# A change to a kernel

A Trainium2 kernel in raw Bass. Each change is traced through the code before it is run; then its result is given, and at the end why.

## The inputs

From the reference program:

~~~python
D_MODEL = 1024
BATCH = 1
SEQ = 512
DEPTH = 2
GRID_W = 64
CHUNK = 128
EPS = 1e-6
MIX_WIDTH = D_MODEL
RET_HEADS = 8
RET_DH = (MIX_WIDTH // 2) // RET_HEADS
RET_WIDTH = RET_HEADS * RET_DH
ROPE_BASE = 10000.0
NA_HEADS = 8
NA_DH = (MIX_WIDTH // 2) // NA_HEADS
NA_WIDTH = NA_HEADS * NA_DH
NA_WIN_R = 8
NA_WIN_C = 16
NA_QBLK = 16
AB_IN_DIM = 4 * RET_WIDTH + 3 * NA_WIDTH
SSD_INNER = 2 * D_MODEL
SSD_HEADDIM = 64
SSD_HEADS = SSD_INNER // SSD_HEADDIM
SSD_GROUPS = 4
SSD_HPG = SSD_HEADS // SSD_GROUPS
SSD_STATE = 128
SSD_CONV = 5
SSD_XBC = SSD_INNER + 2 * SSD_GROUPS * SSD_STATE
SSD_IN_DIM = SSD_INNER + SSD_XBC + 2 * SSD_HEADS
FFN_DIM = 2816
FFN_CONV = 3
N_EVEN = (DEPTH + 1) // 2
N_ODD = DEPTH // 2
CHUNK_2 = 64
N_MIXERS = 4
N_A = len(range(0, DEPTH, N_MIXERS))
N_B = len(range(1, DEPTH, N_MIXERS))
N_C = len(range(2, DEPTH, N_MIXERS))
N_D = len(range(3, DEPTH, N_MIXERS))
Q_BLOCK = 128
MLA_HEADS = 16
MLA_NOPE = 64
MLA_ROPE = 32
MLA_V = 64
def setup_inputs(seed=0):
    out = dict(first_inputs(seed))
    for name, value in second_inputs(seed + 1).items():
        if name != "x":
            out[name + "_2"] = value
    return out
def setup_inputs(seed=0):
    import zlib
    import numpy as np
    out = dict(_drawn_inputs(seed))
    spreads = {}
    factors = {'c_conv_b': 2.952,
     'norm_mix_2': 6.07,
     'norm_ffn_2': 3.682,
     'mla_q_norm_2': 8.0,
     'mla_kv_norm_2': 8.0,
     'mla_q_gain_2': 8.0,
     'mla_k_gain_2': 8.0,
     'mlstm_head_norm_2': 8.0}
    for name, (base, spread) in spreads.items():
        noise = np.random.default_rng([zlib.crc32(name.encode()), seed]).standard_normal(out[name].shape)
        drawn = base * np.exp(spread * noise) if base else spread * noise
        out[name] = __import__('jax').numpy.asarray(drawn.astype(out[name].dtype))
    for name, factor in factors.items():
        out[name] = (out[name] * factor).astype(out[name].dtype)
    return out
~~~

## The kernel

This version passes the check below. Parts that the changes do not touch are left out, as marked.

~~~python
import math
from contextlib import ExitStack
import numpy as np
import concourse.bass as bass
from concourse import mybir
F32 = mybir.dt.float32
F32R = mybir.dt.float32r
ALU = mybir.AluOpType
ACT = mybir.ActivationFunctionType
AX = mybir.AxisListType
P = 128
SEQ = 512
# ... lines 13 to 17 left out
BLOCK = 8 * P
# ... lines 19 to 42 left out
FIRST = {}
_at = 0
for _name, _n in STREAM:
    FIRST[_name] = _at
# ... lines 47 to 97 left out
class At:
    def __init__(self, base, r=None, step=4):
        self.base, self.r, self.step = base, r, step
    def __add__(self, k):
        return At(self.base + k, self.r, self.step)
    def half(self):
        return At(self.base // 2, self.r, self.step // 2)
    def quarter(self):
        return At(self.base // 4, self.r, self.step // 4)
    def value(self, mult=1, plus=0):
        b = self.base * mult + plus
        return b if self.r is None else self.r * (self.step * mult) + b
# ... lines 110 to 118 left out
def build(nc, A, stop=None):
    with ExitStack() as ctx:
        sems = {}
        def sem(name):
            if name not in sems:
                sems[name] = ctx.enter_context(nc.semaphore(name))
            return sems[name]
# ... lines 126 to 128 left out
        def place(name, n, dt=F32, at=None):
            if at is None:
                at = top[0]
                top[0] += (n + 7) // 8 * 8
            assert at + n <= words, (name, at, n, words)
            return nc.alloc_sbuf_tensor_at(name, [P, n], dt, offset=base_byte + 4 * at), at
        xT, _ = place("xT", KT * SEQ)
        wraw, w_at = place("wraw", 4 * BLOCK)
        wlo, _ = place("wlo", 4 * BLOCK, F32R, at=w_at)
        whi, _ = place("whi", 4 * BLOCK, F32R)
# ... lines 139 to 143 left out
        rstd, _ = place("rstd", SEQ)
# ... lines 145 to 150 left out
        over_hn, _ = place("over_hn", 2 * KT * SEQ, at=hn_at)
        cq_parts, _ = place("cq_parts", 6 * SEQ, F32R, at=m_at)
        over_a, _ = place("over_a", 4 * SEQ, at=a_at)
        quarter_lo, _ = place("quarter_lo", 7 * QUARTER, F32R, at=arena_at + MLP_TILES * SEQ + 4 * 2 * QUARTER)
        odd_lo, _ = place("odd_lo", QUARTER, F32R, at=sq_at + QUARTER)
        tok_hi, _ = place("tok_hi", 4 * 2 * QUARTER, F32R, at=arena_at + MLP_TILES * SEQ)
        tok_lo, _ = place("tok_lo", 4 * 2 * QUARTER, F32R, at=m_at)
# ... lines 158 to 172 left out
        def xt(m):
            return xT[:, m * SEQ:(m + 1) * SEQ]
        def mt(m):
            return mT[:, m * SEQ:(m + 1) * SEQ]
        def table_map(kind, at):
            out = {}
            for n, w in TABLES[kind]:
                out[n] = at
                at += w
# ... lines 182 to 204 left out
        def sp_load(sp, i):
            slot = i.base % 4
            sp.dma_start(wraw[:, slot * BLOCK:(slot + 1) * BLOCK],
                         A["w"][bass.ds(i.value(), 1), :, :] if i.r is not None else A["w"][i.base:i.base + 1])\
                .then_inc(sem(f"w_loaded{slot}"), 16)
# ... lines 210 to 278 left out
        def act_split(act, i):
            if i.base >= NBLOCKS:
                return
            slot = i.base % 4
            act.wait_ge(sem(f"w_loaded{slot}"), i.quarter().value(16, 16))
            act.activation(whi[:, slot * BLOCK:(slot + 1) * BLOCK], wraw[:, slot * BLOCK:(slot + 1) * BLOCK],
                           ACT.Copy).then_inc(sem("w_hi"), 1)
        def act_split_quarter(act, i, q):
            at = i % 4 * BLOCK + q * 2 * P
            act.wait_ge(sem(f"w_loaded{i % 4}"), i // 4 * 16 + 16)
            ins = act.activation(whi[:, at:at + 2 * P], wraw[:, at:at + 2 * P], ACT.Copy)
            if q == 3:
                ins.then_inc(sem("w_hi"), 1)
        def dve_split_quarter(dve, i, q):
            at = i % 4 * BLOCK + q * 2 * P
            dve.wait_ge(sem("w_hi"), i + 1)
            ins = dve.tensor_tensor(wlo[:, at:at + 2 * P], wraw[:, at:at + 2 * P], whi[:, at:at + 2 * P], ALU.subtract)
            if q == 3:
                ins.then_inc(sem("w_lo"), 1)
        def dve_split(dve, i):
            if i.base >= NBLOCKS:
                return
            slot = i.base % 4
# ... lines 302 to 310 stand in the diff
                ins.then_inc(sem("w_lo"), 1)
        def low_home(i):
            for f in range(2):
                n = i.base - FIRST[f"mlp_up{f}"] - PLAIN + 2
                if i.r is None and n in (0, 1):
                    return quarter_lo[:, 2 * n * QUARTER:(2 * n + 2) * QUARTER]
            at = i.base % 4 * BLOCK
            return wlo[:, at:at + BLOCK]
        def w_parts(i, c, n=P):
            at = (i.base % 4) * BLOCK + c
            return whi[:, at:at + n], low_home(i)[:, c:c + n]
        def three(pe, out, w, a, start, stop):
            (wh, wl), (ah, al) = w, a
# ... lines 324 to 332 left out
                  ("mix2", 0), ("ffn2", 0), ("mix2", 8), ("ffn2", 8)]
        POSTED = (1, 2, 3, 4)
        def act_rsqrt(act, src, dst, scale, eps, done, lo=0, hi=P, power=-0.5):
            act_order(act, act.activation(dst, src, ACT.Ln, bias=const(eps, lo, hi), scale=scale))
            act.activation(dst, dst, ACT.Exp, scale=power).then_inc(sem(done), 1)
        X_PIECES = (0, 2, 4)
        def act_norm(act, n):
            g, g0 = NORM_G[n]
            for m in range(KT):
                if n == 0:
                    if m == 0:
                        act.wait_ge(sem("moved0"), 32)
                    elif m in X_PIECES:
# ... lines 346 to 361 stand in the diff
                if m == 5 and n > 4:
                    act_split(act, At(FIRST[UP_OF[n]] + 2))
        def act_square(act, m):
            act.activation(mt(m), xt(m), ACT.Square).then_inc(sem("norm_sq"), 1)
        def dve_low(dve, n, m):
            g, g0 = NORM_G[n]
            dve.wait_ge(sem("norm_hi"), 8 * n + m + 1)
            dve.scalar_tensor_tensor(out=hn_parts(m)[1], in0=xt(m), scalar=col(g, g0 + m), in1=hn_parts(m)[0],
                                     op0=ALU.mult, op1=ALU.subtract).then_inc(sem("hn_ready"), 1)
        def dve_norm_sum(dve, n, lo, hi):
            for m in range(lo, hi):
                dve.wait_ge(sem("norm_sq"), 8 * n + m + 1)
                ins = dve.tensor_tensor(mt(0), mt(0), mt(m), ALU.add)
# ... lines 375 to 378 left out
        def pe_norm_sum(pe, n):
# ... lines 380 to 382 left out
            pe.matmul(bank[4][:, :], ones, mt(0), start=True, stop=True).then_inc(sem("norm_sum"), 1)
        def act_norm_rstd(act, n, power=-0.5):
            act.wait_ge(sem("norm_sum"), n + 1)
            act_rsqrt(act, bank[4][:, :], rstd[:, :], 1.0 / DM, EPS, "norm_rstd", power=power)
        def act_first_split(act, name, norm):
            if norm == 0:
                act_split(act, At(FIRST[name] + 2))
            if norm not in POSTED:
                for m in range(KT):
                    act_square(act, m)
            act_split(act, At(FIRST[name] + 3))
            act_norm_rstd(act, norm)
        def dve_first_split(dve, name, norm):
            if norm in POSTED:
                dve_norm_sum(dve, norm, 1, 3)
                dve_split(dve, At(FIRST[name] + 3))
                dve_norm_sum(dve, norm, 3, KT)
                return
            dve_split(dve, At(FIRST[name] + 2))
            dve_norm_sum(dve, norm, 1, KT)
# ... lines 403 to 414 left out
        def act_next(act, name, m):
            n = AHEAD.get(name, next_block)(m)
            if n is not None:
                act_split(act, (n if m.r is not None else At(n)) + FIRST[name])
# ... lines 419 to 422 left out
        def dve_scaled(dve, name, m, norm, out, done, scale=None, view=None, hi=P):
            wait_up(dve, name, m)
            if m.base == 0:
                dve.wait_ge(sem("norm_rstd"), norm + 1)
            src, by = bank[m.base % 4][0:hi, :], rstd[0:hi, :]
# ... lines 428 to 434 left out
        def pe_up(pe, name, norm, segments, between=None):
            b0 = FIRST[name]
            first = 3 if norm in POSTED else 2
            pe_up_first(pe, b0, norm, (0, 0, 1) if norm in POSTED else (0, 3) if norm else (0, 2))
# ... lines 439 to 441 left out
            for lo, hi, read, more in segments:
# ... lines 443 to 445 left out
                for m in tiles(pe, max(lo, first), hi):
# ... lines 447 to 450 left out
                    for k in range(KT):
                        mm = three(pe, bank[m.base % 4][:, :], w_parts(i, k * P), hn_parts(k), k == 0, k == KT - 1)
                        if m.r is None and m.base == first and k == (1 if norm in POSTED else 3):
                            pe_norm_sum(pe, norm)
# ... lines 455 to 457 left out
        def pe_up_first(pe, b0, norm, lags):
            def weights(b):
                pe.wait_ge(sem("w_lo"), b0 + b + 1 + extra(b0))
            for s in range(KT + max(lags[-1], 1)):
                for b, lag in enumerate(lags):
                    if lag:
                        continue
                    if s < KT:
                        if s == 0:
                            weights(b)
                        if b == 0:
                            pe.wait_ge(sem("norm_hi"), 8 * norm + s + 1)
                        (wh, wl), high = w_parts(At(b0 + b), s * P), hn_parts(s)[0]
                        pe.matmul(bank[b][:, :], wh, high, start=s == 0, stop=False)
                        pe.matmul(bank[b][:, :], wl, high, start=False, stop=False)
                for b, lag in enumerate(lags):
                    k = s - max(lag, 1)
                    if not 0 <= k < KT:
                        continue
                    if b == 0:
                        pe.wait_ge(sem("hn_ready"), 8 * norm + k + 1)
                    if lag:
# ... lines 480 to 486 stand in the diff
                                       stop=k == KT - 1)
                    if k == KT - 1:
                        mm.then_inc(sem("w_used"), 1)
        TOKENS = "tokens"
        def pe_tokens(pe, name, lo, read):
            for i in range(4):
                b = FIRST[name] + lo + i
                pe.wait_ge(sem("w_lo"), b + 1 + extra(FIRST[name]))
                for t in range(NT):
                    if i == 0:
                        pe.wait_ge(sem(read), lo - 3 + t)
                    for x in range(2):
                        k = 2 * i + x
                        a = [part[:, t * P:(t + 1) * P] for part in hn_parts(k)]
# ... lines 501 to 504 left out
        def pe_columns(pe, n, out):
            pe.wait_ge(sem("norm_rstd"), n + 1)
            for t in range(NT):
                mm = pe.transpose(out[:, t:t + 1], rstd[0:1, t * P:(t + 1) * P], ident[0:1, 0:1])
# ... lines 509 to 522 left out
        def act_high(act, name, k):
# ... lines 524 to 528 left out
            act.activation(ahi[:, c:c + SEQ], src(k), ACT.Copy).then_inc(sem("a_hi"), 1)
# ... lines 530 to 533 left out
        def split_at(name, K, k):
            return k.r is not None or {"c_out": 2, "ml_out": 1}.get(name, 0) <= k.base < K - 1
        def act_down(act, name, K, begun):
            b0 = FIRST[name]
            for lo, hi in ((0, 4), (4, K - 2), (K - 2, K)):
                for k in tiles(act, lo, hi):
                    if lo or k.base >= begun:
                        act_high(act, name, k)
                    if split_at(name, K, k):
                        act_split(act, k + (b0 + 2))
        def dve_down(dve, name, K, begun):
            b0 = FIRST[name]
            for lo, hi in ((0, 4), (4, K - 2), (K - 2, K)):
                for k in tiles(dve, lo, hi):
                    if lo or k.base >= begun:
                        dve_low_part(dve, name, k)
                    if name == "c_out" and (k.r is not None or k.base < K - 2):
                        dve_gained(dve, k + 2)
                    if split_at(name, K, k):
# ... lines 553 to 555 left out
        def pe_down(pe, name, K, d, free):
            b0 = FIRST[name]
            order = BANKS_FREED.get(name, (4, 5, 6, 7, 0, 1, 2, 3))
            def part(k, m):
# ... lines 560 to 562 left out
            last = K - 1 if d < 4 else K - 2
            for lo, hi in ((2, last),) if name in FIRST_ROWS else ((0, 1), (1, last)):
                for k in tiles(pe, lo, hi):
                    pe.wait_ge(sem("a_lo"), k.value(1, A0[name] + 1))
                    pe.wait_ge(sem("w_lo"), k.value(1, b0 + 1 + extra(b0)))
                    for m in order if lo == 0 else range(KT):
                        if lo == 0:
                            free(pe, m)
                        mm = part(k, m)
                    mm.then_inc(sem("w_used"), 1)
            skew = K - 1 - last
            for s in range(KT + 2 * skew):
# ... lines 575 to 578 left out
                if skew and s < KT:
                    mm = part(At(K - 2), s)
                    if s == KT - 1:
                        mm.then_inc(sem("w_used"), 1)
                if s >= 2 * skew:
                    m = s - 2 * skew
                    part(At(K - 1), m).then_inc(sem("down_done" if m < KT - 1 else "w_used"), 1)
# ... lines 586 to 608 left out
        def wait_down(eng, name, K, d, m):
            if m < KT - 1:
                eng.wait_ge(sem("down_done"), 7 * d + m + 1)
            else:
                eng.wait_ge(sem("w_used"), FIRST[name] + K + extra(FIRST[name]))
        HALF = SEQ // 2
        HALVES = (0, HALF)
        def post_squares(c):
            return bank[c // HALF][:, c:c + HALF]
        def post_sq(m):
            return over_hn[:, m * SEQ:(m + 1) * SEQ]
        def act_post(act, name, K, d):
            act_split(act, At(FIRST[name] + K + 1))
# ... lines 622 to 628 stand in the diff
        def pe_post(pe, d):
            for c in HALVES:
                pe.wait_ge(sem("post_scaled"), 2 * d + (2 if c else 1))
                for m in (KT - 2, 0, KT - 1):
                    if m == 0:
                        pe.wait_ge(sem("post_added"), d + 1)
                    else:
                        pe.wait_ge(sem("post_sq"), 8 * d + m + 1)
                    mm = pe.matmul(post_squares(c), ones, post_sq(m)[:, c:c + HALF], start=m == KT - 2, stop=m == KT - 1)
                mm.then_inc(sem("post_sum"), 1)
            pe.wait_ge(sem("post_rstd"), 2 * d + 1)
            pe_busy(pe, bank[0], 5)
# ... lines 641 to 646 stand in the diff
            dve.tensor_scalar(mt(0), bank[0][:, :], col(g, g0), None, ALU.mult).then_inc(sem("post_scaled"), 1)
            dve.wait_ge(sem("post_scaled"), 2 * d + 1)
            for m in range(1, KT - 2):
                dve.wait_ge(sem("post_sq"), 8 * d + m + 1)
                ins = dve.tensor_tensor(post_sq(0), post_sq(0), post_sq(m), ALU.add)
                if m < KT - 3:
                    dve_order(dve, ins)
# ... lines 654 to 675 stand in the diff
                                             op0=ALU.mult, op1=ALU.mult).then_inc(sem("post_unit"), 1)
                dve_low(dve, d + 1, m - 2)
# ... lines 678 to 684 stand in the diff
                if m < KT:
                    wait_down(dve, name, K, d, m)
                    dve.tensor_tensor(xt(m), xt(m), bank[m][:, :], ALU.add).then_inc(sem("x_ready"), 1)
                if m >= 1 and d < 7:
                    dve_low(dve, d + 1, m - 1)
                if m == 3:
                    dve_split(dve, At(FIRST[name] + K + 1))
        D_OF = {"ab_out": (0, 8), "down0": (1, 22), "c_out": (2, 16), "down1": (3, 22),
                "mla_o": (4, 8), "mlp_down0": (5, 32), "ml_out": (6, 8), "mlp_down1": (7, 32)}
        A0 = {}
        taken = 0
        for name_, (_, k_) in D_OF.items():
            A0[name_] = taken
# ... lines 698 to 721 left out
        def dve_ffn_up(dve, f):
            b0 = FIRST[f"up{f}"]
            for lo, hi in ((0, 4), (4, 40), (40, 44)):
                for m in tiles(dve, lo, hi):
# ... lines 726 to 738 left out
                    dve.scalar_tensor_tensor(out=c[:, 1:SEQ], in0=u[:, 0:SEQ - 1], scalar=col("fw", m + 132 * f),
                                             in1=c[:, 1:SEQ], op0=ALU.mult, op1=ALU.add).then_inc(sem("ffn_left"), 1)
                    dve.wait_ge(sem("ffn_left"), m.value(1, 44 * f + 1))
                    dve.scalar_tensor_tensor(out=c[:, 0:SEQ - 1], in0=u[:, 1:SEQ], scalar=col("fw", m + (132 * f + 88)),
                                             in1=c[:, 0:SEQ - 1], op0=ALU.mult, op1=ALU.add).then_inc(sem("ffn_conv"), 1)
# ... lines 744 to 748 left out
        def pe_ffn_up(pe, f, norm):
            pe_up(pe, f"up{f}", norm, [(2, 4, None, 0), (4, 44, "ffn_u", 44 * f - 3)])
# ... lines 751 to 794 left out
        def block_raw(f, n, q):
            i = first_pair(f) + 2 * n + (q in ("a21", "a22"))
            a = i % 4 * BLOCK + (q in ("a12", "a22")) * QUARTER
            return wraw[:, a:a + QUARTER]
        def wait_block(eng, f, n, second):
            i = first_pair(f) + 2 * n + second
            eng.wait_ge(sem(f"w_loaded{i % 4}"), i // 4 * 16 + 16)
        def quarter_hi(f, q, n):
            freed, half = {"a11": (4, 0), "s1": (4, 1), "a12": (5, 0), "s2": (5, 1), "s3": (2, 0), "s4": (2, 1),
                           "a22": (3, n % 2)}[q]
            a = (FIRST[f"mlp_up{f}"] + freed) % 4 * BLOCK + half * QUARTER
            return whi[:, a:a + QUARTER]
# ... lines 807 to 825 left out
        def pool_pairs(pool, f):
# ... lines 827 to 833 left out
            for m in range(MLP_TILES):
                pool.wait_ge(sem("mlp_hidden"), relu_done(f, m))
                pool.tensor_tensor(tile(m), tile(m), rstd[:, :], ALU.mult).then_inc(sem("sum_pool"), 1)
        def act_mlp_up(act, f):
            name, norm = f"mlp_up{f}", 5 + 2 * f
            g, g0 = NORM_G[norm]
# ... lines 840 to 842 left out
            def token_high(t):
# ... lines 844 to 847 left out
                act.activation(tok_hi[:, token(t)], mT[:, token(t)], ACT.Copy).then_inc(sem("sum_copied"), 1)
            def high(q, n):
# ... lines 850 to 859 left out
                act.activation(quarter_hi(f, q, n), src, ACT.Copy).then_inc(sem("w_hi"), 1)
            def copy_z(n):
# ... lines 862 to 866 left out
                act.activation(pair_bank(n, "z"), pair_bank(n, "x"), ACT.Copy).then_inc(sem("sum_copied"), 1)
# ... lines 868 to 879 left out
            def copy_w(n):
# ... lines 881 to 883 left out
                act.activation(w_copy(n), pair_bank(n, "w"), ACT.Copy).then_inc(sem("sum_copied"), 1)
            for m in range(PLAIN):
                if m == 0:
                    for j in range(KT):
                        act_square(act, j)
                    act_split(act, At(FIRST[name] + 3))
                    for j in range(4):
                        ins = act.activation(over_a[:, j * SEQ:(j + 1) * SEQ], xt(j), ACT.Copy, scale=col(g, g0 + j))
                    ins.then_inc(sem("sum_copied"), 1)
                    act_norm_rstd(act, norm, -1.0)
# ... lines 894 to 909 left out
            for n in range(PAIRS):
# ... lines 911 to 927 left out
                else:
                    act_split(act, At(FIRST[f"mlp_down{f}"]))
# ... lines 930 to 939 left out
            act_split(act, At(FIRST[f"mlp_down{f}"] + 1))
# ... lines 941 to 946 left out
        def dve_mlp_up(dve, f):
            name, norm = f"mlp_up{f}", 5 + 2 * f
            g, g0 = NORM_G[norm]
            def tokens(t):
# ... lines 951 to 955 left out
                if t == "t4":
                    dve.wait_ge(sem("sum_dve"), summed(f, "t2"))
                    dve.wait_ge(sem("norm_sum"), norm + 1)
                for j in range(4):
                    less = over_a[:, j * SEQ + HALF_N:(j + 1) * SEQ] if t == "t3" else mT[:, token("t1" if t == "t2" else "t2", j)]
                    ins = dve.scalar_tensor_tensor(out=mT[:, token(t, j)], in0=xt(4 + j)[:, half], scalar=col(g, g0 + 4 + j),
# ... lines 962 to 969 left out
            def block_sum(q, n):
# ... lines 971 to 979 left out
                a, b, op = {"s1": (block_raw(f, n, "a21"), block_raw(f, n, "a22"), ALU.add),
# ... lines 981 to 984 left out
            def low(q, n):
                dve.wait_ge(sem("w_hi"), split(f, q, n))
                src = sum_raw(q) if q in SUM_AT else block_raw(f, n, q)
                dve.tensor_tensor(quarter_low(q, n), src, quarter_hi(f, q, n), ALU.subtract).then_inc(sem("w_lo"), 1)
            def sum_w(n):
                dve.wait_ge(sem("w_used"), used(f, "s2", n))
                dve.wait_ge(sem("sum_copied"), w_copied(f, n))
                dve.tensor_tensor(pair_bank(n, "w"), pair_bank(n, "z"), w_copy(n), ALU.add).then_inc(sem("sum_dve"), 1)
            def sum_c(n):
                dve.wait_ge(sem("w_used"), used(f, "s3", n))
                dve.tensor_tensor(pair_tile(n, 1, 1), pair_bank(n, "z"), w_copy(n), ALU.add).then_inc(sem("sum_dve"), 1)
            for m in range(PLAIN):
                if m == 0:
                    dve_first_split(dve, name, norm)
# ... lines 999 to 1054 left out
        def pe_mlp_up(pe, f, norm):
            pe_up(pe, f"mlp_up{f}", norm, [(2, 4, None, 0), (4, PLAIN, "mlp_relu", 32 * f - 3)])
# ... lines 1057 to 1098 left out
        def dve_softplus(dve, k, y, t, stages=(0, 1, 2, 3)):
# ... lines 1100 to 1103 left out
            if 1 in stages:
                dve.wait_ge(sem("sp_exp"), k + 1)
                dve.tensor_scalar(w, u, 1.0, None, ALU.add).then_inc(sem("sp_w"), 1)
# ... lines 1107 to 1113 left out
            if 3 in stages:
                dve_order(dve, dve.tensor_tensor(l, l, c, ALU.add))
                dve.scalar_tensor_tensor(out=y, in0=y, scalar=0.0, in1=l, op0=ALU.max, op1=ALU.add)\
# ... lines 1117 to 1143 left out
        def pe_softmax(pe, n0, items, soft, turned, turn_banks, first, before, hook, begun, part=None, turn_ahead=False):
            N = len(items)
            lo, hi = part or (0, N + 3)
            def turn(n):
# ... lines 1148 to 1151 left out
                for e in range(2):
                    pe.wait_ge(sem("item_normed"), 2 * (n0 + n) + e + 1)
                    out, at = turn_at(turn_banks, n, e, w)
                    for c in range(0, w, P):
                        mm = pe.transpose(out[:, at + c:at + c + P], soft(n, e)[:, c:c + P], ident)
# ... lines 1157 to 1180 left out
        def act_softmax(act, n0, items, soft, turned, turn_banks, hook, part=None):
            N = len(items)
            lo, hi = part or (0, N + 3)
            for n in range(lo, hi):
                if 0 <= n - 2 < N:
# ... lines 1186 to 1190 left out
                    if 2 * w <= SEQ:
                        ins = act.activation(turned(m)[:, 0:2 * w], bank[turn_banks(m)[0]][:, 0:2 * w], ACT.Copy)
                    else:
                        for e in range(2):
                            ins = act.activation(turned(m)[:, e * w:e * w + w], bank[turn_banks(m)[e]][:, 0:w], ACT.Copy)
# ... lines 1196 to 1203 left out
        def dve_softmax(dve, n0, items, soft, ready, hook, part=None):
            N = len(items)
            lo, hi = part or (0, N + 1)
            for n in range(lo, hi):
                if n < N:
# ... lines 1209 to 1213 left out
                    for e in range(2):
                        dve.wait_ge(sem("item_scored"), 2 * (n0 + n) + (2 if it["shared"] else e + 1))
                        ins = dve.tensor_tensor_reduce(out=soft(n, e)[:, 0:w], in0=it["score"][e], in1=it["bias"][e],
                                                       scale=1.0, scalar=NEG, op0=ALU.add, op1=ALU.max,
# ... lines 1218 to 1324 left out
        def act_turn_values(act):
            for i in range(4):
                act.wait_ge(sem("na_banked"), i + 1)
                act.activation(vs_na[:, 2 * i * SEQ:(2 * i + 1) * SEQ], bank[6 + i % 2][:, :], ACT.Copy)\
# ... lines 1329 to 1332 left out
        def dve_rotary(dve, n, parts=(0, 1, 2)):
# ... lines 1334 to 1342 left out
            if 2 in parts:
                dve.wait_ge(sem("rot_sin"), n + 1)
                dve.tensor_tensor(x, x, t, ALU.add).then_inc(sem("rot_done"), 1)
# ... lines 1346 to 1429 left out
        def act_retention(act):
            for j in range(4):
# ... lines 1432 to 1439 left out
                act.activation(tile(RV + j), bank[2 + j % 2][:, :], ACT.Copy).then_inc(sem("ret_out"), 1)
# ... lines 1441 to 1453 left out
        def gn_dve(dve, n):
            for j, s in gn_steps(n):
                y = tile(RV + j)
                if s == 3:
                    dve.wait_ge(sem("gn_rstd"), j + 1)
                    dve.wait_ge(sem("ret_gate"), j + 1)
                    dve_order(dve, dve.tensor_tensor(y, y, rstd[:, :], ALU.mult))
                    dve.scalar_tensor_tensor(out=y, in0=y, scalar=col("gn_g", j), in1=tile(RG + j), op0=ALU.mult,
                                             op1=ALU.mult).then_inc(sem("gn_done"), 1)
        def gn_act(act, n):
            for j, s in gn_steps(n):
                if s == 0:
                    act.wait_ge(sem("gn_mean"), j + 1)
                    act.activation(tile(RV + j), bank[4][:, :], ACT.Copy).then_inc(sem("gn_centered"), 1)
                if s == 2:
# ... lines 1469 to 1471 left out
                    act_rsqrt(act, bank[4][:, :], rstd[:, :], 1.0, EPS, "gn_rstd")
# ... lines 1473 to 1502 left out
        def na_collect(act, n):
            if n % 4 == 3:
                j = n // 4
                act.wait_ge(sem("item_valued"), n + 1)
                act.activation(tile(NV + j).rearrange("p (r c) -> p c r", r=ROWS),
                               bank[6 + j % 2][:, :].rearrange("p (c r) -> p c r", r=ROWS), ACT.Copy)\
                    .then_inc(sem("na_out"), 1)
        def pool_na_tables(pool):
# ... lines 1511 to 1519 left out
            for h in range(8):
                if h in (4, 6):
                    pool.wait_ge(sem("ret_scored"), 8 * (h // 2))
                for v, shift in enumerate((16, 8, 0)):
                    a = NA_BIAS + h * RPB_READ + shift * 15
                    pool.tensor_tensor(wide(na_table(h, v), [8, SPAN], [1, ROWS]),
                                       wide(arena[:, a:a + 1], [15, SPAN], [1, ROWS]),
                                       wide(ab["namask"][:, v * 256:v * 256 + 1], [8, SPAN], [1, ROWS]), ALU.add)\
# ... lines 1528 to 1536 left out
        def pe_na(pe, part):
# ... lines 1538 to 1544 left out
            pe_softmax(pe, 0, NA_ITEMS, na_soft, na_turned, na_turn_banks, na_first, na_before, hook, 0, part, turn_ahead=True)
        def act_na(act, part):
# ... lines 1547 to 1552 left out
            act_softmax(act, 0, NA_ITEMS, na_soft, na_turned, na_turn_banks, hook, part)
        def dve_na(dve, part):
# ... lines 1555 to 1562 left out
            dve_softmax(dve, 0, NA_ITEMS, na_soft, ready, hook, part)
# ... lines 1564 to 1623 left out
        def ssd_th(j):
            return mt(6 + j % 2)
# ... lines 1626 to 1643 left out
        def act_c_up(act):
# ... lines 1645 to 1648 left out
            for lo, hi in C_SPANS:
                for m in c_tiles(act, lo, hi):
# ... lines 1651 to 1663 left out
                    if lo == 9 and m.base == 12:
                        act.wait_ge(sem("gates_turned"), 3)
                        act.activation(bias_s, bank[7][:, 0:256], ACT.Copy).then_inc(sem("gates_small"), 1)
# ... lines 1667 to 1672 left out
        def dve_c_up(dve):
            def taps(m, between=None):
                c, u = cbuf(m), ubuf(m)
                dve.wait_ge(sem("c_center"), m.value())
                for i, (tap, s) in enumerate(((1, -1), (0, -2), (3, 1), (4, 2))):
# ... lines 1678 to 1680 left out
                    dve.scalar_tensor_tensor(out=o, in0=a, scalar=col("cw", m + (24 * tap - 1)), in1=o, op0=ALU.mult,
                                             op1=ALU.add).then_inc(sem("c_conv" if i == 3 else "c_tap"), 1)
# ... lines 1683 to 1706 left out
        def dve_z(dve, j):
# ... lines 1708 to 1710 left out
            dve.tensor_tensor(ssd_z(j), bank[5][:, :], rstd[:, :], ALU.mult).then_inc(sem("ssd_z"), 1)
        def dve_dt(dve, m):
            if m == 0:
                dve.wait_ge(sem("c_read"), 1)
                dve_order(dve, dve.tensor_scalar(ssd_dt, ssd_dt, col("dtb", 0, 0, 64), None, ALU.add))
# ... lines 1716 to 1727 left out
        def act_dt(act, m):
# ... lines 1729 to 1736 left out
            if m == 7:
                act.wait_ge(sem("gates_turned"), 1)
                act.activation(la_s, bank[5][:, 0:256], ACT.Copy).then_inc(sem("gates_small"), 1)
            if m == 9:
                act.wait_ge(sem("gates_turned"), 2)
                act.activation(ssd_cs[0:32, :], bank[6][0:32, :], ACT.Copy).then_inc(sem("cs_row"), 1)
                act.activation(ssd_cs[32:64, :], bank[6][32:64, :], ACT.Copy, scale=-1.0).then_inc(sem("cs_row"), 1)
# ... lines 1744 to 1768 left out
        def pool_decays(pool):
            pool.wait_ge(sem("cs_row"), 2)
            pool.dma_start(A["cs"], ssd_cs).then_inc(sem("rows_stored"), 16)
            def raised(h):
# ... lines 1773 to 1777 left out
                for d, out in enumerate((ssd_raised(h), ssd_back(h))):
                    ins = pool.tensor_tensor(out.rearrange("p (t j) -> p t j", t=NT),
                                             ssd_row(h, d).rearrange("p (t j) -> p t j", t=NT),
                                             wide(ssd_bias(h, 0, d), [64, NT], [0, P]), ALU.add)
# ... lines 1782 to 1790 left out
            def added(j):
# ... lines 1792 to 1794 left out
                if j % 4:
                    pool.tensor_tensor(ssd_squares(1), ssd_squares(1), ssd_squares(0), ALU.add).then_inc(sem("squares_added"), 1)
# ... lines 1797 to 1877 left out
        def act_copy_x(act, g, i):
# ... lines 1879 to 1881 left out
            act.activation(ssd_x(3 - i), bank[4][:, :], ACT.Copy).then_inc(sem("ssd_x"), 1)
        def act_ssd(act):
# ... lines 1884 to 1912 left out
            for q in range(64):
                if q % 4 == 0:
                    act_split(act, At(Z0 + q // 4 + 3))
# ... lines 1916 to 1930 left out
            act_split(act, At(FIRST["c_out"] + 3))
# ... lines 1932 to 1937 left out
        def dve_ssd(dve):
            def skip(j):
                y = tile(XC + j)
                dve.wait_ge(sem("ssd_valued"), 4 * (j + 1))
                dve.scalar_tensor_tensor(out=y, in0=y, scalar=col("dskip", j), in1=bank[6 + j % 2][:, :], op0=ALU.mult,
                                         op1=ALU.add).then_inc(sem("ssd_y"), 1)
# ... lines 1944 to 2009 left out
        def mla_rq(j):
            return sq[:, 0:SEQ] if j % 2 == 0 else rstd[:, :]
# ... lines 2012 to 2021 left out
        latent_rstd = mt(6), mt(7)
# ... lines 2023 to 2026 left out
        def latent_sq(m):
            return mt(7) if m == 2 else sq[:, (m % 3 % 2) * SEQ:(m % 3 % 2 + 1) * SEQ]
# ... lines 2029 to 2060 left out
        def act_latent_high(act, i):
            a, b, _, n = RMS[i]
            for m in range(a, b):
                act.wait_ge(sem("mla_hn"), m + 1)
                act.activation(latent_parts(m)[0], tile(32 + m), ACT.Copy).then_inc(sem("mla_hi"), 1)
# ... lines 2066 to 2084 left out
        def dve_rope_key(dve, stage):
# ... lines 2086 to 2090 left out
            else:
                dve_rotate(dve, krope(), 1, "krope")
                dve.wait_ge(sem("krope"), 3)
                dve.tensor_tensor(krope(), krope(), mla_sin(1), ALU.add).then_inc(sem("krope"), 1)
# ... lines 2095 to 2118 left out
        def pe_mla_proj(pe):
# ... lines 2120 to 2129 left out
            def project(i):
# ... lines 2131 to 2138 left out
                for k in range(kt):
                    if UNITS[i][0] == "v":
                        t = UNITS[i][1] % NT * P
                        w, a = [part[:, t:t + P] for part in latent_parts(k0 + k)], w_parts(At(b), k * SEQ, SEQ)
# ... lines 2143 to 2177 left out
        def act_mla_proj(act):
# ... lines 2179 to 2182 left out
            def read(i):
# ... lines 2184 to 2186 left out
                if kind == "rope":
                    act.activation(q_rope(j), src[:, :], ACT.Copy, scale=col("qgr")).then_inc(sem("rope_read"), 1)
# ... lines 2189 to 2192 left out
                elif kind == "q":
                    act.activation(q_plain(j), src[:, :], ACT.Copy, scale=col("qgn"))
# ... lines 2195 to 2197 left out
                else:
                    a = j % NT * DM + j // NT * SEQ
                    act.activation(vs_mla[:, a:a + SEQ], src[:, :], ACT.Copy).then_inc(sem("proj_read"), 1)
# ... lines 2201 to 2205 left out
            for i in range(len(UNITS) + 2):
                if i < len(UNITS):
                    read(i)
                if i in MLA_SPLITS:
                    act_split(act, mla_split(i))
# ... lines 2211 to 2214 left out
                if i == 13:
# ... lines 2216 to 2218 left out
                    act.activation(q_minus, q_scale, ACT.Copy, scale=-1.0).then_inc(sem("q_scaled"), 1)
# ... lines 2220 to 2225 left out
        def pool_mla(pool):
            for s in range(16):
# ... lines 2228 to 2233 left out
                pool.tensor_tensor(pair_squares(s), pair_squares(s), other, ALU.add).then_inc(sem("pair_sq"), 1)
# ... lines 2235 to 2246 left out
        def dve_mla_proj(dve):
            def rope(g):
# ... lines 2249 to 2253 left out
                dve.tensor_tensor(q_turned_rope(g), q_rope(g), mla_sin(i), ALU.add).then_inc(sem("q_built"), 1)
# ... lines 2255 to 2284 left out
        def mla_collect(act, j):
            act.wait_ge(sem("item_valued"), len(NA_ITEMS) + j // 2 * 8 + 7 + j % 2)
            act.activation(over_hn[:, j * SEQ:(j + 1) * SEQ], bank[4 + j % 2][:, :], ACT.Copy).then_inc(sem("mla_out"), 1)
        def pe_mla_step(pe, s):
# ... lines 2289 to 2311 left out
            def turn(n):
# ... lines 2313 to 2320 left out
                for e in range(2):
                    pe.wait_ge(sem("item_normed"), 2 * (n0 + n) + e + 1)
                    out, at = turn_at(mla_turn_banks, n, e, w)
# ... lines 2324 to 2509 left out
        def dve_ml_weights(dve):
# ... lines 2511 to 2513 left out
            dve.tensor_tensor(w_s.rearrange("p (t g) -> p t g", t=NT), cv, gv, ALU.add).then_inc(sem("ml_w"), 1)
# ... lines 2515 to 2535 left out
        def act_ml_gates(act, m):
# ... lines 2537 to 2544 left out
            if m == 6:
                for i, dst in enumerate((g_s, f_s)):
                    act.wait_ge(sem("gates_turned"), i + 1 + 3)
                    act.activation(dst, bank[4 + i][:, 0:144], ACT.Copy).then_inc(sem("gates_small"), 1)
            if m == 7:
                act.wait_ge(sem("gates_turned"), 3 + 3)
                act.activation(ml_c, bank[6][0:NGATE, :], ACT.Copy, scale=-1.0).then_inc(sem("ml_c"), 1)
            if m == 8:
                act.wait_ge(sem("gates_turned"), 4 + 3)
                act.activation(c_s, bank[7][:, 0:144], ACT.Copy, scale=-1.0).then_inc(sem("gates_small"), 1)
        def pool_ml(pool):
# ... lines 2556 to 2573 left out
            def squares(h):
                pool.wait_ge(sem("group_sq"), 2 * h + 2 + 16)
                pool.tensor_tensor(sq[:, 0:SEQ], sq[:, 0:SEQ], sq[:, SEQ:2 * SEQ], ALU.add).then_inc(sem("squares_added"), 1)
# ... lines 2577 to 2709 left out
        def dve_ml(dve):
# ... lines 2711 to 2717 left out
            def clamp(n):
# ... lines 2719 to 2721 left out
                dve.tensor_scalar(ml_clamped(n), bc_ml[:, h * SEQ + t * P:h * SEQ + (t + 1) * P],
                                  w_s[:, t * 4 + h:t * 4 + h + 1], CAP, ALU.add, ALU.min).then_inc(sem("ml_clamped"), 1)
            def gate_read(j):
                m = At(ML_O + j)
                wait_up(dve, "ml_in", m)
                dve.tensor_tensor(tile(16 + j), bank[0][:, :], rstd[:, :], ALU.mult).then_inc(sem("ml_read"), 1)
# ... lines 2728 to 2809 left out
        def act_out(act, name):
            d, K = D_OF[name]
# ... lines 2812 to 2816 left out
        def dve_out(dve, name):
            d, K = D_OF[name]
# ... lines 2819 to 2823 left out
        def pe_out(pe, name):
            d, K = D_OF[name]
# ... lines 2826 to 2828 left out
        def _(sp):
# ... lines 2830 to 2841 left out
            for m in range(KT):
                sp.wait_ge(sem("x_ready"), 56 + m + 1)
                sp.dma_start(A["out"][m * P:(m + 1) * P, :], xt(m)).then_inc(sem("out_stored"), 16)
            sp.wait_ge(sem("out_stored"), 16 * KT)
        @block.gpsimd
        def _(pool):
# ... lines 2848 to 2856 left out
            pool.wait_ge(sem("x_ready"), 8)
# ... lines 2858 to 2863 left out
            pool.wait_ge(sem("x_ready"), 24)
# ... lines 2865 to 3049 left out
~~~

## The check

Each version is built for the chip and then run in the instruction-level simulator with its race detector on. The run must end, and the outputs must be finite and agree with the reference within bounds. A version can fail by a data race, a semaphore race, a deadlock, NaN or inf, wrong values, a read of memory that it has not written, or a refusal by the build. The simulator fills memory that was never written with NaN and refuses most reads of bytes that still belong to an earlier tile. The race detector takes semaphore waits and drains, with what follows from them, as order. Queue order serves between TensorE's matmuls and transposes, except in the row-tile case below; on another engine it does not order a compute instruction's write after an earlier compute instruction's read, whatever the distance. It also counts as data races, when nothing orders them, two engines on one PSUM bank and 32-partition quadrant, reads included; two matmuls from different row tiles of one tiling mode into one bank and quadrant; and two Pool instructions in which different Q7 cores both read or both write the same 16 partitions, the cores being counted from each operand's start partition. A wait on an engine's compute instruction covers its earlier compute instructions. Most reads of SBUF or PSUM bytes last written under another tensor's name are refused, padding included.

## Change 1, to the kernel above

~~~diff
--- before.py
+++ after.py
@@ -302,9 +302,17 @@
             dve.wait_ge(sem("w_hi"), i.value(1, 1 + extra(i.base)))
             dve.tensor_tensor(low_home(i), wraw[:, slot * BLOCK:(slot + 1) * BLOCK],
                               whi[:, slot * BLOCK:(slot + 1) * BLOCK], ALU.subtract).then_inc(sem("w_lo"), 1)
-        def dve_split_half(dve, i, part):
+        def act_split_half(act, i, part):
             at = i.base % 4 * BLOCK + part * (BLOCK // 2)
-            dve.wait_ge(sem("w_hi"), i.base + 1)
+            act.wait_ge(sem(f"w_loaded{i.base % 4}"), i.base // 4 * 16 + 16)
+            act.activation(whi[:, at:at + BLOCK // 2], wraw[:, at:at + BLOCK // 2], ACT.Copy)\
+                .then_inc(sem("w_hi" if part else "post_split"), 1)
+        def dve_split_half(dve, i, part, d):
+            at = i.base % 4 * BLOCK + part * (BLOCK // 2)
+            if part:
+                dve.wait_ge(sem("w_hi"), i.base + 1)
+            else:
+                dve.wait_ge(sem("post_split"), d + 1)
             ins = dve.tensor_tensor(wlo[:, at:at + BLOCK // 2], wraw[:, at:at + BLOCK // 2], whi[:, at:at + BLOCK // 2],
                                     ALU.subtract)
             if part:
@@ -346,16 +354,17 @@
                         act.wait_ge(sem(f"moved{X_PIECES.index(m)}"), 16)
                 else:
                     if n in POSTED and m == 0:
-                        act.wait_ge(sem("post_unit"), 10 * n - 8)
+                        act.wait_ge(sem("post_unit"), POST_UNITS * (n - 1) + 2)
                         act.activation(hn_parts(0)[0][:, 0:HALF], xt(0)[:, 0:HALF], ACT.Copy, scale=col(g, g0))
                     act.wait_ge(sem("x_ready"), 8 * (n - 1) + m + 1)
                 if n in POSTED and m == 0:
                     act.activation(hn_parts(0)[0][:, HALF:SEQ], xt(0)[:, HALF:SEQ], ACT.Copy, scale=col(g, g0))\
                         .then_inc(sem("norm_hi"), 1)
-                    act_square(act, 0)
                     continue
                 act.activation(hn_parts(m)[0], xt(m), ACT.Copy, scale=col(g, g0 + m)).then_inc(sem("norm_hi"), 1)
                 if n in POSTED:
+                    if m == 1:
+                        act_square(act, 0)
                     act_square(act, m)
                 if n == 0 and m == 1 or n > 4 and m == 2:
                     act_split(act, At(FIRST[UP_OF[n]] + 1))
@@ -480,7 +489,7 @@
                         if k == 0:
                             weights(b)
                             if norm in POSTED:
-                                pe.wait_ge(sem("post_unit"), 10 * norm - 7 + b)
+                                pe.wait_ge(sem("post_unit"), post_unit(norm - 1, b))
                         mm = three(pe, bank[b][:, :], w_parts(At(b0 + b), k * P), hn_parts(k), k == 0, k == KT - 1)
                     else:
                         mm = pe.matmul(bank[b][:, :], w_parts(At(b0 + b), k * P)[0], hn_parts(k)[1], start=False,
@@ -622,7 +631,8 @@
             for m in range(KT):
                 wait_down(act, name, K, d, m)
                 act.activation(post_sq(m), bank[m][:, :], ACT.Square).then_inc(sem("post_sq"), 1)
-            act_split(act, At(FIRST[name] + K + 2))
+            act_split_half(act, At(FIRST[name] + K + 2), 0)
+            act_split_half(act, At(FIRST[name] + K + 2), 1)
             for c in HALVES:
                 act.wait_ge(sem("post_sum"), 2 * d + (1 if c == 0 else 2))
                 act_rsqrt(act, post_squares(c), rstd[:, c:c + HALF], 1.0 / DM, EPS, "post_rstd")
@@ -641,6 +651,9 @@
         def pe_busy(pe, out, n):
             for _ in range(n):
                 pe.matmul(out[:, 0:2 * P], ones, base_t[:, 0:2 * P], start=True, stop=True)
+        POST_UNITS = 12
+        def post_unit(d, m):
+            return POST_UNITS * d + 4 + m + 1
         def dve_post(dve, name, K, d, g, g0):
             dve_split(dve, At(FIRST[name] + K + 1))
             dve.wait_ge(sem("post_sq"), 8 * d + 1)
@@ -654,22 +667,19 @@
                 else:
                     ins.then_inc(sem("post_added"), 1)
             dve.tensor_scalar(mt(1), bank[1][:, :], col(g, g0 + 1), None, ALU.mult).then_inc(sem("post_scaled"), 1)
-            dve_split_half(dve, At(FIRST[name] + K + 2), 0)
+            for part in range(2):
+                dve_split_half(dve, At(FIRST[name] + K + 2), part, d)
+            dve.wait_ge(sem("post_scaled"), 2 * d + 2)
             for i, c in enumerate(HALVES):
                 dve.wait_ge(sem("post_rstd"), 2 * d + i + 1)
-                y, x = mt(0)[:, c:c + HALF], xt(0)[:, c:c + HALF]
-                dve.tensor_tensor(y, y, rstd[:, c:c + HALF], ALU.mult).then_inc(sem("post_unit"), 1)
-                dve.wait_ge(sem("post_unit"), 10 * d + 2 * i + 1)
-                dve.tensor_tensor(x, x, y, ALU.add).then_inc(sem("x_ready" if i else "post_unit"), 1)
-                if i == 0:
-                    dve_split_half(dve, At(FIRST[name] + K + 2), 1)
-            dve.wait_ge(sem("post_scaled"), 2 * d + 2)
-            dve.tensor_tensor(mt(1), mt(1), rstd[:, :], ALU.mult).then_inc(sem("post_unit"), 1)
-            dve.wait_ge(sem("post_unit"), 10 * d + 4)
-            dve.tensor_tensor(xt(1), xt(1), mt(1), ALU.add).then_inc(sem("x_ready"), 1)
+                for m in range(2):
+                    y, x = mt(m)[:, c:c + HALF], xt(m)[:, c:c + HALF]
+                    dve.tensor_tensor(y, y, rstd[:, c:c + HALF], ALU.mult).then_inc(sem("post_unit"), 1)
+                    dve.wait_ge(sem("post_unit"), POST_UNITS * d + ((1, 3), (5, 6))[i][m])
+                    dve.tensor_tensor(x, x, y, ALU.add).then_inc(sem("x_ready" if i else "post_unit"), 1)
             for m in range(2, KT + 2):
                 if m == 3:
-                    dve.wait_ge(sem("post_unit"), 10 * d + 5)
+                    dve.wait_ge(sem("post_unit"), post_unit(d, 2))
                     dve.tensor_tensor(xt(2), xt(2), mt(2), ALU.add).then_inc(sem("x_ready"), 1)
                 if m < KT:
                     dve.scalar_tensor_tensor(out=mt(m), in0=bank[m][:, :], scalar=col(g, g0 + m), in1=rstd[:, :],
@@ -678,7 +688,7 @@
         def pool_post(pool, d):
             pool.wait_ge(sem("x_ready"), 8 * d + 3)
             for m in range(3, KT):
-                pool.wait_ge(sem("post_unit"), 10 * d + m + 3)
+                pool.wait_ge(sem("post_unit"), post_unit(d, m))
                 pool.tensor_tensor(xt(m), xt(m), mt(m), ALU.add).then_inc(sem("x_ready"), 1)
         def dve_add(dve, name, K, d):
             for m in range(KT + 1):
~~~

### Trace

1. The diff, hunk by hunk.
 - Splits: new `act_split_half` (whi, wraw, `w_hi`, new semaphore `post_split`); `dve_split_half` takes `d` and waits on `post_split` for part 0.
 - `act_norm`: the `post_unit` wait is now `POST_UNITS * (n - 1) + 2`, and `act_square(act, 0)` moves to m == 1.
 - `pe_up_first`: the wait becomes `post_unit(norm - 1, b)`.
 - `act_post`: one split becomes two halves.
 - `POST_UNITS = 12` and `post_unit(d, m)` are defined.
 - `dve_post`: both split halves come before the units, and tiles 0 and 1 are updated by column halves (mt, xt, rstd, `post_unit`, `x_ready`).
 - `pool_post`: its wait uses `post_unit(d, m)`.

2. Names. Do `POST_UNITS` and `post_unit` exist when `act_norm` and `pe_up_first` run? Both are locals of `build`, looked up when the bodies are called, and the engine bodies stand after line 2826. They resolve. Further callers of `dve_split_half` in left-out lines cannot be seen.

3. `post_unit` count for d=0. i=0, m=0: y gives 1, the wait is 1, x gives 2. i=0, m=1: y gives 3, the wait is 3, x gives 4. i=1, m=0: y gives 5, the wait is 5, x goes to `x_ready` 1. i=1, m=1: y gives 6, the wait is 6, x goes to `x_ready` 2. The loop m=2..7 adds six: 7 to 12. The total is 12, equal to `POST_UNITS`. `post_unit(0,2)` = 7 is the instruction for m=2; `post_unit(0,3)` = 8 for m=3; `post_unit(0,7)` = 12 for m=7. For d=3 the base is 36, the first y is 37 and the last is 48. The table `((1, 3), (5, 6))` agrees.

4. `x_ready`. DVE gives 8d+1 and 8d+2 for tiles 0 and 1, then 8d+3 for tile 2 at m == 3. Pool waits for 8d+3, then for `post_unit(d, m)`, and gives five more, making 8. Could Pool's increments meet an earlier wait? Pool starts only after DVE's third, as the printed wait says, so each value has one author.

5. DVE read-after-write. `mt(0)` comes from `post_scaled` 2d+1, already waited for. `mt(1)` is now read at i=0, m=1; is the needed wait still ahead of it? `dve.wait_ge(sem("post_scaled"), 2 * d + 2)` stands before the loop, so it is. Each x reads y after the matching `post_unit` wait. rstd columns 0..255 are covered by `post_rstd` 2d+1, and 256..511 by 2d+2. ACT's second rsqrt writes only the upper columns while DVE reads the lower ones. The later full-width reads follow the second wait.

6. ACT reading tile 0 early. `act.wait_ge(... POST_UNITS * (n - 1) + 2)` meets the lower half of xt(0), which is what the next activation reads. DVE may then write xt(0)'s upper half and xt(1)'s lower half, both disjoint from it. The destination `hn_parts(0)[0]` overlaps the squares in `over_hn`; could PE still be reading squares? ACT has already waited for `post_sum` 2d+2 in `act_post`, which covers the second half's matmuls as well. `post_added`, which PE waited for, covers DVE's sums. For m=1 ACT waits for 8(n-1)+2, and this DVE instruction also covers the earlier lower half of xt(1).

7. The moved square. For n=1, m=0: high parts, `norm_hi` 9, then `continue`. m=1: wait for `x_ready` 2, `norm_hi` 10, square 0 (`norm_sq` 9), square 1 (`norm_sq` 10). m=7 ends at 16. `dve_norm_sum(dve, norm, 1, 3)` begins with the wait for 8n+2 = 10, which is after both squares. Square 0 overwrites mt(0), whose last DVE reader gave `x_ready` 1; square 1 overwrites mt(1), whose reader gave `x_ready` 2. Both are covered. Nothing printed waits for `norm_sq` 8n+1 alone in the posted path.

8. PE banks. With lags (0, 0, 1), only b=2 enters the lagged branch, so the wait is 12(norm-1)+7. That is DVE's read of `bank[2]` for m=2. The old value 10·norm-7+2 = 10(norm-1)+5 named the same instruction. Banks 0 and 1 start after `norm_hi` 8·norm+1, issued by ACT behind its rsqrt reads of both banks. DVE's tensor_scalar reads of them were met by `post_scaled` in `pe_post`. `pe_busy` writes bank 0 after `post_rstd` 2d+1, and the new DVE half operations read no bank, so no bank conflict appears.

9. Weight halves. `place("wlo", ..., at=w_at)` shares wraw's bytes. Can DVE's part 0 destroy what ACT still copies? Part 0 writes columns 0..511 of the slot after `post_split`, which ACT gives on completing that half; ACT's part 1 reads 512..1023. DVE's part 1 waits for `w_hi` i+1, given by ACT's part 1. Each half of wraw is read before its overwrite under the name wlo, so the other-name rule holds too. The `w_loaded` wait, `base // 4 * 16 + 16`, equals `quarter().value(16, 16)` in `act_split`, so reuse of whi carries the same order.

10. Counts of the split semaphores. `w_hi` gets one increment per block, from part 1, and `w_lo` one from DVE's part 1, whose printed `if part:` leads to it. `post_split` gets one per post: d=0..3 give 1..4, and DVE waits d+1. ACT is its sole author. All four blocks lie before the mlp section, and the old wait used bare `i.base + 1` too. The number of semaphores already used is left out; one more name is added.

11. Deadlock. ACT issues both halves after its squares and before waiting for `post_sum`. DVE's `post_split` wait follows `post_added` and both `post_scaled`, so PE can proceed with `pe_post` regardless. ACT's halves need the block loaded, the same condition as the full split before. DVE then waits for `post_rstd`, which ACT gives after `post_sum`. At m=2, `dve_low(dve, d + 1, 0)` needs `norm_hi` 8(d+1)+1, which needs only `x_ready` 8d+1, already issued. At m=3 it needs `norm_hi` +2, which needs `x_ready` 8d+2, also issued. No cycle forms.

12. Operands and values. The new ACT copies are [128, 512] SBUF to SBUF, fp32 into F32R as in the full split. The halves of mt, xt and rstd are plain fp32 SBUF operands. Columns 0..255 and 256..511 of tiles 0 and 1 are each scaled once and added once, so the arithmetic is unchanged.

13. Weighing. The riskiest new access is DVE's write of the lower wlo half over wraw while ACT copies the upper half; `post_split` and the disjoint columns close it. The renumbered `post_unit` agrees at every printed waiter. What remains is unseen waiters on `post_unit` and the semaphore total. The forecast is that the version passes.

Verdict before the run: it passes the check (chance of passing: 88 in 100).

### Result

The version passed the check. It also gave the right result on a Trainium2 chip.

## Why change 1 passed

A near version failed with a data race:

~~~text
RaceCondition: Single-core race (core 0)
READ(mT_57) without proper synchronization with prior op WRITE(mT_57) which is DVE instruction #321, but this READ is only synchronized with DVE instructions through #320.
Prior Instruction I-6217 : DVE TensorTensor wait:S[post_rstd]>=2 out=[dt.float32@mT_57_set+256:[[4096, 128], [1, 256]]] in=[dt.float32@mT_57_set+256:[[4096, 128], [1, 256]], dt.float32@rstd_58_set+256:[[512, 128], [1, 256]]] op=AluOpType.mult  update:S[post_unit]++1
[cut]
~~~

From that version to this one:

~~~diff
--- before.py
+++ after.py
@@ -676,5 +676,5 @@
                     y, x = mt(m)[:, c:c + HALF], xt(m)[:, c:c + HALF]
                     dve.tensor_tensor(y, y, rstd[:, c:c + HALF], ALU.mult).then_inc(sem("post_unit"), 1)
-                    dve.wait_ge(sem("post_unit"), POST_UNITS * d + 3 * i + m + 1 + (m > i))
+                    dve.wait_ge(sem("post_unit"), POST_UNITS * d + ((1, 3), (5, 6))[i][m])
                     dve.tensor_tensor(x, x, y, ALU.add).then_inc(sem("x_ready" if i else "post_unit"), 1)
             for m in range(2, KT + 2):
~~~

The easiest place to break is the wait between `dve.tensor_tensor(y, y, rstd[:, c:c + HALF], ALU.mult)` and the add that reads y in `dve_post`. Only the first column half gives its x increments to `post_unit`, so the values after y are 1, 3, 5, 6. The table `((1, 3), (5, 6))[i][m]` names exactly these.

The near version computed `3 * i + m + 1 + (m > i)`, which gives 1, 3, 4, 5. At i=1, m=0 it waits for 4, already reached by the x add of i=0, m=1, so nothing covers the multiply that has just written `mt(0)` in columns 256 to 511. The message shows that write: DVE TensorTensor on `mT_57_set+256`, `wait:S[post_rstd]>=2`, `update:S[post_unit]++1`, which is d=0, i=1, m=0. The unnamed reader is likely the following `dve.tensor_tensor(x, x, y, ALU.add)`, synchronized only through #320. At i=1, m=1 the old value 5 is also one short of 6; not run past the first report.

The rule comes from the check, which takes semaphore waits and drains as order, and from the Trainium skill's Vector engine page: the DRAIN does not make a same-engine read-after-write safe.

The trace in hindsight. The forecast was right. Step 3 decided it: it counted 1, 3, 5, 6 and a total of 12, the values that the near version missed in the second half. Step 5 applied them to each x add. Step 6 took the overlap of `hn_parts(0)[0]` with `over_hn` from left-out lines, and step 10 took the position of the blocks before the mlp section likewise. The pass settles the open doubts about unseen waiters on `post_unit` and the one added semaphore, and the chip gave the right result in its run.

To carry over. When a loop over column halves sends some increments to another semaphore in its last trip, list the counter after each instruction and compare every wait with the list. Where a wait on the write's own counter is what orders a same-engine DVE read of a fresh result, it must name at least the value that the write gives, since one less can already be met.
